# A change to a kernel

A Trainium2 kernel in raw Bass. Each change is traced through the code before it is run; then its result is given, and at the end why.

## The inputs

From the reference program:

~~~python
D_MODEL = 1024
BATCH = 1
SEQ = 128
DEPTH = 1
DEC_BATCH = 1
DEC_SEQ = 512
PAST_LEN = 256
GRID_W = 64
H_Q = 8
H_KV = 2
HD = 128
ROPE_F = HD // 4
ROPE_THETA = 10000.0
Q_BLOCK = 128
D_INNER = 2 * D_MODEL
SSD_P = 64
H_SSD = D_INNER // SSD_P
SSD_G = 8
SSD_N = 128
CONV_K = 5
CHUNK = 128
D_FF = 4 * D_MODEL
ALPHA = (2.0 * DEPTH) ** 0.25
BETA = (8.0 * DEPTH) ** -0.25
EPS = 1e-6
Q_DIM = H_Q * HD
KV_DIM = H_KV * HD
BC_DIM = SSD_G * SSD_N
XBC_DIM = D_INNER + 2 * BC_DIM
DT_DIM = 2 * H_SSD
GATE_DIM = 2 * D_MODEL
IN_DIM = Q_DIM + 2 * KV_DIM + D_INNER + XBC_DIM + DT_DIM + GATE_DIM
SPLIT_IDX = [Q_DIM, Q_DIM + KV_DIM, Q_DIM + 2 * KV_DIM, Q_DIM + 2 * KV_DIM + D_INNER,
             Q_DIM + 2 * KV_DIM + D_INNER + XBC_DIM, Q_DIM + 2 * KV_DIM + D_INNER + XBC_DIM + DT_DIM]
kernel_name = "hybrid_gqa_ssd_diffusion_prefix_step"
~~~

The reference program's inputs, by name, type and shape:

~~~text
x_prompt: float32 [1, 128, 1024]
x_sample: float32 [1, 512, 1024]
cache_k: float32 [1, 1, 256, 2, 128]
cache_v: float32 [1, 1, 256, 2, 128]
state_ssd: float32 [1, 1, 2, 32, 64, 128]
c: float32 [1, 1024]
c_ctx: float32 [1024]
w_mod: float32 [1, 1024, 6144]
b_mod: float32 [1, 6144]
w_in: float32 [1, 1024, 9792]
q_norm: float32 [1, 128]
k_norm: float32 [1, 128]
conv_w: float32 [1, 5, 4096]
conv_b: float32 [1, 4096]
a_log: float32 [1, 2, 32]
dt_bias: float32 [1, 2, 32]
d_skip: float32 [1, 32]
ssd_norm: float32 [1, 2048]
w_attn_o: float32 [1, 1024, 1024]
w_ssd_o: float32 [1, 2048, 1024]
w_out: float32 [1, 1024, 1024]
ln1_g: float32 [1, 1024]
ln1_b: float32 [1, 1024]
w_mlp1: float32 [1, 1024, 4096]
b_mlp1: float32 [1, 4096]
w_mlp2: float32 [1, 4096, 1024]
b_mlp2: float32 [1, 1024]
ln2_g: float32 [1, 1024]
ln2_b: float32 [1, 1024]
~~~

## The kernel

This version passes the check below. Parts that the changes do not touch are left out, as marked.

~~~python
import math
from contextlib import ExitStack, contextmanager
import concourse.bass as bass
from concourse import mybir
F32 = mybir.dt.float32
F32R = mybir.dt.float32r
ACT = mybir.ActivationFunctionType
ALU = mybir.AluOpType
AX = mybir.AxisListType
P = 128
D = 1024
KT = D // P
CTX, LAT, PAST = 128, 512, 256
NT = (CTX + LAT) // P
HQ, HKV, HD = 8, 2, 128
DI = 2 * D
NH, SP_ = 32, 64
NG, NS = 8, 128
R = NH // NG
BC = NG * NS
# ... lines 21 to 23 left out
EPS = 1e-6
SCALE = HD ** -0.5
C_Q = 0
C_Z = HQ * HD + 2 * HKV * HD
C_XBC = C_Z + DI
C_DT = C_XBC + XBC
C_G = C_DT + 2 * NH
TP = CTX + 2 + LAT + 2
HALF = TP // 2
NCONV = CTX + 2 + LAT
BW = 256
K_ID, K_LE, K_GE, K_GT, K_LT, K_ONE, K_COS, K_SIN = (P * n for n in (0, 1, 2, 3, 4, 5, 6, 10))
K_ALL = 14 * P
GRID_W, ROPE_THETA = 64, 10000.0
Q_CONV, Q_CB, Q_SN, Q_B1, Q_BM, Q_C = 0, 160, 192, 208, 240, 288
Q_ALL = 304
def tok(t):
    return 0 if t == 0 else 2 + t * P
def count(sem, step=1, start=0):
    return {"sem": sem, "step": step, "base": start, "k": 0, "round": None, "per": 0}
def value(c, back=0):
    v = c["step"] * (c["base"] + c["k"] - back)
    assert v > 0, "a wait stands where there is something to wait for"
    return v if c["round"] is None else c["round"] * (c["per"] * c["step"]) + v
def step(c, n=1):
    c["k"] += n
    return c["step"]
def due(c, back=0):
    step(c)
    return value(c, back)
def some(c, back=0):
    n = c["base"] + c["k"] - back
    assert c["round"] is None or n > 0, "in a loop every round waits"
    return n > 0
# ... lines 58 to 60 left out
def rounds(eng, n, *counts):
    with eng.Fori(0, n) as i:
        for c, per in counts:
            c["base"], c["k"], c["round"], c["per"] = c["base"] + c["k"], 0, i, per
        yield i
        for c, per in counts:
            assert c["k"] == per, f"{c['sem']}: {c['k']} signals in a round, not {per}"
    for c, per in counts:
        c["base"], c["k"], c["round"] = c["base"] + n * per, 0, None
def build(nc, a, outs):
# ... lines 71 to 85 left out
    with ExitStack() as ctx:
        def sb(n, shape, dt=F32):
            return ctx.enter_context(nc.sbuf_tensor(n, shape, dt))
        def sem(n):
            return ctx.enter_context(nc.semaphore(n))
        raw = sb("raw", [P, 2, KT, BW])
        whi = sb("whi", [P, 2, KT, BW], F32R)
        wlo = sb("wlo", [P, 2, KT, BW], F32R)
        hh = sb("hh", [P, KT, TP], F32R)
        hl = sb("hl", [P, KT, TP], F32R)
        cst = sb("cst", [P, K_ALL])
        colp = sb("colp", [P, Q_ALL])
        siluc = sb("siluc", [P, 2 * KT])
        ssplit = sb("ssplit", [P, KT, 4], F32R)
        modc = sb("modc", [P, 6 * KT, 2])
# ... lines 101 to 105 left out
        mv = sb("mv", [P, NT, 4])
# ... lines 107 to 113 left out
        ident = cst[:, K_ID:K_ID + P]
# ... lines 115 to 127 left out
                                   **{x: y for x, y in zip(names[1:], shape[1:])})
        c0 = Carve()
        xin = c0(NT, D)
# ... lines 131 to 137 stand in the diff
        cvo = c1(2, NCONV)
        cvs = c1(2, NCONV)
        nst = c1(2, NT, P)
# ... lines 141 to 239 left out
        lnr2 = raw[:, 0].rearrange("p (a k) n -> p a (k n)", a=2)
        xq = xo
        acc = ctx.enter_context(nc.psum_tensor("acc", [P, 4, 512], F32))
# ... lines 243 to 250 stand in the diff
            acst_ok acs_out kcr_in kct_out rot_ok
            out_kv zst_out0 zst_out1 gst_out0 gst_out1 qts_out0 qts_out1 score_ready max_ok exp_ok prob_ok
            pv_ready att_hi att_ok att_in av_in
# ... lines 254 to 260 left out
            ff_ok final_ok out_done norm_in g1_in hb_first_out""".split() + [f"mod_in{r}" for r in range(KT)]
        s = {n: ctx.enter_context(nc.semaphore(n)) for n in names}
        OPEN = ("nat_out", "conv_out", "zst_out", "gst_out", "qts_out")
        pair = lambda n: [count(s[n + b], 16, 1 if n in OPEN else 0) for b in "01"]
        W = lambda ap: ap.rearrange("(k p) n -> p k n", p=P)
        w_mod, w_in = W(a["w_mod"][0]), W(a["w_in"][0])
# ... lines 267 to 273 stand in the diff
        U_AO = U_G + 4 * 2 * D // BW
        U_SO = U_AO + KT
        U_OUT = U_SO + KT
# ... lines 277 to 298 left out
                return p // NT if p % NT == NT - 1 else None
            return DI // BW + (p - N_ZP) // 4 if (p - N_ZP) % 4 == 3 else None
        RX, RB, RC = DI // P // 4, BC // P // 4, BC // P // 4
# ... lines 302 to 308 stand in the diff
            sp.dma_start(prow[0:32, 1], cw[P:160]).then_inc(s["rows_in"], 16)
            sp.dma_start(prow[32:64, 1], rows(a["conv_b"])).then_inc(s["rows_in"], 16)
            sp.dma_start(prow[64:80, 1], rows(a["ssd_norm"])).then_inc(s["rows_in"], 16)
            sp.dma_start(prow[80:112, 1], rows(a["b_mlp1"])).then_inc(s["rows_in"], 16)
            sp.dma_start(prow[0:48, 2], rows(a["b_mod"])).then_inc(s["rows_in"], 16)
            sp.dma_start(prow[0:8, 3], a["c_ctx"].rearrange("(c p) -> c p", p=P)).then_inc(s["rows_in"], 16)
# ... lines 315 to 331 stand in the diff
                step(mlo)
            sp.dma_start(wdt, w_in[:, :, C_DT:C_DT + 2 * NH]).then_inc(s["dt_in"], 16)
            sp.dma_start(dtb, a["dt_bias"].rearrange("o a h -> o (a h)")[0].partition_broadcast(P)).then_inc(s["dt_in"], 16)
            sp.dma_start(alg, a["a_log"].rearrange("o a h -> o (a h)")[0].partition_broadcast(P)).then_inc(s["dt_in"], 16)
            with rounds(sp, RX + RB + RC - 1, (raws[0], 1), (raws[1], 1), (mraws[0], 1), (mraws[1], 1),
                        (lo, 2), (mlo, 2)) as i:
# ... lines 338 to 340 left out
                        sp.wait_ge(lo["sem"], value(lo, 2))
                    load(b, w_in[:, :, bass.ds(i * (2 * BW) + (C_XBC + (b + 2) * BW), BW)])
                for b in range(2):
                    step(mlo)
                    sp.wait_ge(mlo["sem"], value(mlo, 2))
                    sp.dma_start(mraw[:, b], w_mod[:, :, bass.ds(i * (2 * BW) + (10 + b) * BW, BW)]).then_inc(mraws[b]["sem"], step(mraws[b]))
# ... lines 347 to 351 left out
                            sp.wait_ge(lo["sem"], value(lo, 2))
# ... lines 353 to 355 left out
                sp.wait_ge(lo["sem"], value(lo, 2))
# ... lines 357 to 359 left out
            sp.dma_start(nrow[:, 0], a["q_norm"][0].partition_broadcast(P)).then_inc(s["norm_in"], 16)
# ... lines 361 to 368 left out
                sp.wait_ge(c["sem"], value(c))
            for c in pair("conv_out"):
                step(c, 2 * 2 * (RB + RC))
                sp.wait_ge(c["sem"], value(c))
# ... lines 373 to 377 left out
                sp.dma_start(flat(bnx[b]), bn_d[c]).then_inc(bnin[b]["sem"], step(bnin[b]))
                sp.dma_start(flat(xs[b]), xs_d[c]).then_inc(xsin[b]["sem"], step(xsin[b]))
# ... lines 380 to 382 left out
                sp.dma_start(ctx_t[b], bct_d[c][:, NG:]).then_inc(ctin[b]["sem"], step(ctin[b]))
# ... lines 384 to 437 left out
                        sp.wait_ge(z["sem"], value(z))
# ... lines 439 to 464 left out
                sp.wait_ge(c["sem"], value(c))
# ... lines 466 to 484 left out
                sp.wait_ge(c["sem"], value(c))
            gat_in = pair("gat_in")
            def gate_in(k):
                sp.dma_start(gat[:, k % 2], g_d[k]).then_inc(gat_in[k % 2]["sem"], step(gat_in[k % 2]))
# ... lines 489 to 502 left out
                    sp.wait_ge(lo["sem"], value(lo, 2))
# ... lines 504 to 511 left out
                sp.wait_ge(c["sem"], value(c))
# ... lines 513 to 520 left out
                        sp.wait_ge(lo["sem"], value(lo, 2))
# ... lines 522 to 533 left out
                    sp.wait_ge(lo["sem"], value(lo, 2))
# ... lines 535 to 539 left out
                        sp.wait_ge(lo["sem"], value(lo, 2))
# ... lines 541 to 544 left out
                        sp.wait_ge(lo["sem"], value(lo, 2))
# ... lines 546 to 549 left out
                        sp.wait_ge(lo["sem"], value(lo, 2))
# ... lines 551 to 557 left out
                    sp.wait_ge(lo["sem"], value(lo, 2))
# ... lines 559 to 562 left out
                    sp.wait_ge(lo["sem"], value(lo, 2))
                load(b % 2, w_2[:, 3 * KT:4 * KT, b * BW:(b + 1) * BW])
            sp.wait_ge(lo["sem"], value(lo, 1))
            sp.dma_start(lnr2[:, 0], a["ln2_g"][0].partition_broadcast(P)).then_inc(s["rows2_in"], 16)
            sp.dma_start(lnr2[:, 1], a["ln2_b"][0].partition_broadcast(P)).then_inc(s["rows2_in"], 16)
            for t in range(NT):
                sp.wait_ge(s["final_ok"], t + 1)
                dst = y_p[0] if t == 0 else y_s[0, (t - 1) * P:t * P]
# ... lines 571 to 573 left out
        def _(po):
# ... lines 575 to 577 left out
            turned, silu = count(s["turned_free"]), count(s["conv_silu"])
            step(turned)
            def store_turned(u, dst):
                po.wait_ge(turned["sem"], due(turned))
                po.dma_start(dst, nst[:, u]).then_inc(nat_out[u]["sem"], step(nat_out[u]))
            def store_conv(u, g):
                po.wait_ge(silu["sem"], due(silu))
                to = bct_d[:, :, g]
                po.dma_start(to[0], cvs[:, u, 0:P]).then_inc(conv_out[u]["sem"], step(conv_out[u]))
                po.dma_start(to[1:NT].rearrange("c p o t -> p c (o t)"),
                                                cvs[:, u, 2 + P:NCONV].rearrange("p (c t) -> p c t", t=P)).then_inc(conv_out[u]["sem"], step(conv_out[u]))
# ... lines 589 to 605 left out
                    po.wait_ge(copied["sem"], due(copied))
                    po.dma_start(qkt_d[h], qts[:, h % 2]).then_inc(qo[h % 2]["sem"], step(qo[h % 2]))
# ... lines 608 to 617 left out
            po.wait_ge(free["sem"], value(free))
# ... lines 619 to 637 left out
                            po.wait_ge(free["sem"], value(free))
                            po.dma_start(z_d.rearrange("t p c -> p t c")[:, part, b * BW:(b + 1) * BW],
                                         zst[:, part]).then_inc(z["sem"], step(z))
# ... lines 641 to 643 left out
                        po.wait_ge(free["sem"], value(free))
                        po.dma_start(g_d[u], gst[:, u % 2]).then_inc(go[u % 2]["sem"], step(go[u % 2]))
# ... lines 646 to 650 left out
            for d, buf in ((0, hF), (1, hB)):
                dst = out_st[0, 0, d].rearrange("(j h) q n -> (h q) j n", h=2)
# ... lines 653 to 673 left out
                po.wait_ge(free["sem"], due(free))
                po.dma_start(m1_d[n], ast[:, n % 2]).then_inc(ao[n % 2]["sem"], step(ao[n % 2]))
            for c in ao:
                po.wait_ge(c["sem"], value(c))
# ... lines 678 to 686 left out
        def _(pe):
            lo, ready, free = count(s["lo_done"]), count(s["acc_ready"]), count(s["acc_free"])
            mlo, mod_used = count(s["mod_lo_done"]), count(s["mod_used"])
            turned, tfree, silu = count(s["turned"]), count(s["turned_free"]), count(s["conv_silu"])
            mcopied = count(s["mod_copied"])
            def mul(out, l, r, first=True, last=True):
                return pe.matmul(out, l, r, start=first, stop=last)
            pe.wait_ge(s["rows_in"], 16 * 9)
            for j, n, q in ((0, P, Q_CONV), (1, 112, P), (2, 48, Q_BM), (3, 16, Q_C)):
                last = pe.transpose(tp[:, 0, q:q + n], prow[0:n, j], ident[0:n, 0:n])
            last.then_inc(s["rows_turned"], 1)
            def mod_block(wh, wl, out):
                for k in range(KT):
                    last_k = k == KT - 1
                    if last_k:
                        mul(out[0:2], ssplit[:, k, 0:2], wl[:, k], False, False)
                    last = mul(out, ssplit[:, k], wh[:, k], k == 0, last_k)
                    if not last_k:
                        mul(out[0:2], ssplit[:, k, 0:2], wl[:, k], False, False)
                return last
            def mod_columns(out, rows, n):
                for j in range(n):
# ... lines 709 to 744 stand in the diff
                    step(free)
                    if some(free, 2):
                        pe.wait_ge(free["sem"], value(free, 2))
                    for k in range(KT):
                        for m, w in ((mh, whi), (mh, wlo), (ml, whi)):
                            last = mul(acc[:, 2 * u, 0:BW], m[:, k, tok(t):tok(t) + P], w[:, slot, k],
                                       k == 0 and w is whi and m is mh, k == KT - 1 and m is ml)
                    last.then_inc(ready["sem"], step(ready))
            def turn_tile(n):
                pe.wait_ge(silu["sem"], due(silu))
                step(tfree)
                if some(tfree, 1):
                    pe.wait_ge(tfree["sem"], value(tfree, 1))
                for t in range(NT):
# ... lines 759 to 769 stand in the diff
                    pe.wait_ge(mlo["sem"], due(mlo))
                    mod_block(mwh[:, b], mwl[:, b], tp[0:4, 2, b * BW:(b + 1) * BW]).then_inc(mod_used["sem"], step(mod_used))
                if turning:
                    turn_tile(3)
                pe.wait_ge(mrows["sem"], due(mrows))
                step(mcopied)
# ... lines 776 to 787 stand in the diff
            pe.wait_ge(s["dt_dve"], 1)
            pe.wait_ge(mcopied["sem"], value(mcopied))
            pe.wait_ge(tfree["sem"], value(tfree))
            for k in range(KT):
                for w, m in ((wdh, hh), (wdh, hl), (wdl, hh)):
# ... lines 793 to 800 left out
                        pe.wait_ge(lo["sem"], due(lo))
                        n_block(b, mh, ml)
            def qkv_block(n):
                pe.wait_ge(lo["sem"], due(lo))
                n_block(n % 2, hh, hl)
            turned, tfree = count(s["qk_turned"]), count(s["qk_copied"])
            def turn_heads(n):
                pe.wait_ge(s["rot_ok"], n + 1)
                step(tfree, 2)
                if some(tfree, 2):
                    pe.wait_ge(tfree["sem"], value(tfree, 2))
                for h in range(2):
                    for t in range(NT):
                        dst = tp[:, 2 * h + 1, 0:P] if t == 0 else tp[:, 2 * h, (t - 1) * P:t * P]
                        last = pe.transpose(dst, rot[:, n % 2, t, h * HD:(h + 1) * HD], ident)
                    last.then_inc(turned["sem"], step(turned))
# ... lines 817 to 843 left out
            pe.wait_ge(tfree["sem"], value(tfree))
# ... lines 845 to 853 left out
            last.then_inc(turned["sem"], step(turned))
            step(tfree)
            pieces = count(s["acc_ready"])
            def z_tile(p):
                slot, t, u = p // NT % 2, p % NT, p % 2
                if t == 0:
                    pe.wait_ge(lo["sem"], due(lo))
                step(free)
                pe.wait_ge(free["sem"], value(free, 2))
# ... lines 863 to 866 left out
                last.then_inc(ready["sem"], step(ready))
            def gate_piece(n):
                unit, half = n // 2, n % 2
                slot, sub = unit // 2 % 2, unit % 2
                if n % 4 == 0:
                    pe.wait_ge(lo["sem"], due(lo))
                step(free)
                pe.wait_ge(free["sem"], value(free, 2))
# ... lines 875 to 879 left out
                last.then_inc(ready["sem"], step(ready))
# ... lines 881 to 892 left out
                pe.wait_ge(btin["sem"], due(btin))
                pe.wait_ge(ctin[b]["sem"], due(ctin[b]))
                if some(qok):
                    pe.wait_ge(qok["sem"], value(qok))
                for g in range(NG):
                    last = mul(tp[:, g // 4, (g % 4) * P:(g % 4 + 1) * P], btx[:, g], ctx_t[b][:, g])
                last.then_inc(cbr["sem"], step(cbr))
# ... lines 900 to 902 left out
                        pe.wait_ge(hbin[q // 2]["sem"], due(hbin[q // 2]))
                    step(car)
                    if some(car, 1):
                        pe.wait_ge(car["sem"], value(car, 1))
                else:
                    if some(stc):
                        pe.wait_ge(stc["sem"], value(stc))
# ... lines 910 to 924 left out
                last.then_inc(quad["sem"], step(quad))
# ... lines 926 to 930 left out
                        pe.wait_ge(xd["sem"], due(xd))
                    states(q, b, sbk, c)
                pe.wait_ge(m_ok["sem"], due(m_ok))
# ... lines 934 to 936 left out
                        pe.wait_ge(qok["sem"], value(qok, 2))
# ... lines 938 to 940 left out
                last.then_inc(grp["sem"], step(grp))
# ... lines 942 to 945 left out
            pe.wait_ge(tfree["sem"], value(tfree))
            products(0)
            pe.wait_ge(bnin[0]["sem"], due(bnin[0]))
# ... lines 949 to 953 left out
            pe.wait_ge(qok["sem"], value(qok))
            pe.wait_ge(stc["sem"], value(stc))
# ... lines 956 to 960 left out
                        pe.wait_ge(h0c["sem"], value(h0c, 2))
# ... lines 962 to 964 left out
                    last.then_inc(h0t["sem"], step(h0t))
# ... lines 966 to 974 left out
                        pe.wait_ge(bnin[j % 2]["sem"], due(bnin[j % 2]))
                    pe.wait_ge(xwo["sem"], due(xwo))
                    step(bfree)
                    if some(bfree, 2):
                        pe.wait_ge(bfree["sem"], value(bfree, 2))
# ... lines 980 to 982 left out
                    last.then_inc(bst["sem"], step(bst))
# ... lines 984 to 986 left out
                    pe.wait_ge(bfree["sem"], value(bfree))
                    pe.wait_ge(h0c["sem"], value(h0c))
                b = (c + 1) % 2
                products(b)
                pe.wait_ge(bnin[b]["sem"], due(bnin[b]))
# ... lines 992 to 995 left out
            pe.wait_ge(free["sem"], value(free))
            pe.wait_ge(qok["sem"], value(qok))
# ... lines 998 to 1007 left out
                        pe.wait_ge(expd["sem"], value(expd, 2))
# ... lines 1009 to 1015 left out
                        pe.wait_ge(expd["sem"], value(expd, 2))
                    for r in range(R):
                        last = mul(acc[:, 2 * u, r * P:(r + 1) * P], qT[:, R * g + r, LAT:], qT[:, HQ + g, LAT:])
                last.then_inc(score["sem"], step(score))
# ... lines 1020 to 1170 left out
        def _(act):
# ... lines 1172 to 1175 left out
            def split_hi(slot):
                act.wait_ge(raws[slot]["sem"], due(raws[slot]))
                act.activation(whi[:, slot], raw[:, slot], ACT.Copy).then_inc(hi["sem"], step(hi))
            var, dev = count(s["var_ok"]), count(s["dev_ok"])
            def roots(ap):
                act.wait_ge(var["sem"], due(var))
                act.activation(ap, ap, ACT.Sqrt).then_inc(dev["sem"], step(dev))
            def out_of_acc(dst, src, func):
                act.wait_ge(ready["sem"], due(ready))
                act.activation(dst, src, func).then_inc(free["sem"], step(free))
            act.wait_ge(s["rows_turned"], 1)
            act.wait_ge(s["turned_free"], 1)
            act.activation(siluc[:], tp[:, 0, Q_C:Q_C + 2 * KT], ACT.Silu).then_inc(steps["sem"], step(steps))
# ... lines 1189 to 1223 stand in the diff
            nat_out, conv_out = pair("nat_out"), pair("conv_out")
            step(tfree)
            def evacuate(n):
                act.wait_ge(padded["sem"], due(padded))
                out_of_acc(xpad[:, n % 2, 2:2 + TP].rearrange("p (a b) -> p a b", a=2),
                           acc[:, 2 * (n % 2):2 * (n % 2) + 2, 0:HALF], ACT.Copy)
            def smooth(n, stored):
# ... lines 1231 to 1234 left out
                act.activation(cvs[:, n % 2], cvo[:, n % 2], ACT.Silu).then_inc(silu["sem"], step(silu))
            def turned_out(n):
                act.wait_ge(turned["sem"], due(turned))
# ... lines 1238 to 1240 left out
                act.activation(nst[:, n % 2, 0], tp[:, 1, 0:P], ACT.Copy)
                act.activation(nst[:, n % 2, 1:NT].rearrange("p t c -> p (t c)"), tp[:, 0], ACT.Copy).then_inc(tfree["sem"], step(tfree))
            mraws = pair("mraw_in")
            def split_mod_hi(b):
                act.wait_ge(mraws[b]["sem"], due(mraws[b]))
# ... lines 1246 to 1252 stand in the diff
                    if n % 2 == 0:
                        split_mod_hi(n // 2)
                    else:
                        split_hi(n // 2)
                    if turning and n:
# ... lines 1258 to 1265 stand in the diff
            padded = count(s["conv_ok"])
# ... lines 1267 to 1273 stand in the diff
                xbc_round(True, False)
            with rounds(act, RB, *every, *turning, *storing):
                xbc_round(True, True)
            with rounds(act, RC, *every, *storing):
                xbc_round(False, True)
            act.wait_ge(s["dt_in"], 48)
            act.activation(wdh[:], wdt, ACT.Copy).then_inc(s["dt_act"], 1)
            act.activation(alg, alg, ACT.Exp).then_inc(steps["sem"], step(steps))
            act.wait_ge(s["dt_pe"], 1)
            act.activation(dtt.rearrange("p (a b) -> p a b", a=2), tp[0:2 * NH, 0:2, 0:HALF], ACT.Copy).then_inc(s["dt_act"], 1)
# ... lines 1284 to 1286 left out
            def heads_out(n):
                for h in range(2):
# ... lines 1289 to 1292 left out
                    act.activation(qts[:, h, 0:LAT], tp[:, 2 * h], ACT.Copy).then_inc(qc["sem"], step(qc))
# ... lines 1294 to 1300 left out
            def decays_in(n):
                c, g = n // NG, n % NG
                src = acs_d[:, c, R * g:R * g + R].rearrange("d r t -> d (r t)").partition_broadcast(P)
# ... lines 1304 to 1434 left out
            def exps(n):
# ... lines 1436 to 1439 left out
                if n < N_SCORE:
                    sc = acc[:, 2 * u:2 * u + 2].rearrange("p a b -> p (a b)")[:, 0:LAT + PAST]
                    act.activation(pr[:, u], sc, ACT.Exp, bias=sm[:, u, 0:1], scale=SCALE,
                                             accum_out=sm[:, u, 4:5]).then_inc(ex["sem"], step(ex))
                else:
                    for r in range(R):
                        last = act.activation(pr[:, u, r * P:(r + 1) * P], acc[:, 2 * u, r * P:(r + 1) * P], ACT.Exp,
                                              bias=sm[:, u, r:r + 1], scale=SCALE, accum_out=sm[:, u, 4 + r:5 + r])
# ... lines 1448 to 1512 left out
            half, msum, mhi = count(s["w_half"]), count(s["merge_sum"]), count(s["merge_hi"])
# ... lines 1514 to 1543 left out
            def modulate(t):
# ... lines 1545 to 1549 left out
                for k in range(ks.stop):
                    last = act.activation(hft[:, t % 2, k], turned_at(t, k), ACT.Identity,
                                          bias=modc[:, 3 * KT + k, m:m + 1], scale=modc[:, 4 * KT + k, m:m + 1])
# ... lines 1553 to 1592 left out
        def _(dve):
# ... lines 1594 to 1596 left out
            def do(ins):
                ins.then_inc(dv["sem"], step(dv))
                dve.wait_ge(dv["sem"], value(dv))
            def split_lo(slot):
                dve.wait_ge(hi["sem"], due(hi))
                dve.tensor_tensor(wlo[:, slot], raw[:, slot], whi[:, slot].bitcast(F32), ALU.subtract).then_inc(lo["sem"], step(lo))
            def over(ap, *shape):
                return ap.unsqueeze(len(ap.shape)).broadcast_to([P, *shape])
# ... lines 1605 to 1607 left out
            dve.wait_ge(s["rows_turned"], 1)
            dve.tensor_copy(colp[:], tp[:, 0, 0:Q_ALL]).then_inc(s["turned_free"], 1)
            dve.wait_ge(s["turned_free"], 1)
            var, dev = count(s["var_ok"]), count(s["dev_ok"])
            def statistics(t, src):
                for j in range(2):
                    last = dve.bn_stats(st6[:, t, j], src[:, j * 512:(j + 1) * 512])
                do(last)
                do(dve.bn_aggr(mv[:, t, 0:2], st6[:, t, 0:2].rearrange("p a b -> p (a b)")))
            def gathered(t):
                do(dve.bn_aggr(mv[:, t, 0:2], st6[:, t].rearrange("p a b -> p (a b)")))
            def deviations():
                dve.tensor_scalar(mv[:, :, 2], mv[:, :, 1], EPS, None, ALU.add).then_inc(var["sem"], step(var))
                inverses()
            def inverses():
                dve.wait_ge(dev["sem"], due(dev))
                do(dve.reciprocal(mv[:, :, 2], mv[:, :, 2]))
                do(dve.scalar_tensor_tensor(mv[:, :, 3], mv[:, :, 0], -1.0, mv[:, :, 2], ALU.mult, ALU.mult))
# ... lines 1626 to 1628 left out
            def normed(t, dst, src):
                return dve.tensor_scalar(dst, src, mv[:, t, 2:3], mv[:, t, 3:4], ALU.mult, ALU.add)
            dve.wait_ge(s["cond_hi"], 1)
            dve.tensor_tensor(ssplit[:, :, 2:4], siluc[:].rearrange("p (c k) -> p k c", k=KT),
                              ssplit[:, :, 0:2].bitcast(F32), ALU.subtract).then_inc(s["cond_lo"], 1)
            mhi, mlo = count(s["mod_hi_done"]), count(s["mod_lo_done"])
# ... lines 1635 to 1672 stand in the diff
                o, x = cvo[:, n % 2], xpad[:, n % 2]
                step(silu)
                if some(silu, 2):
                    dve.wait_ge(silu["sem"], value(silu, 2))
                do(dve.tensor_scalar(o, x[:, 0:NCONV], w(0), colp[:, bass.ds(ct + Q_CB, 1)], ALU.mult, ALU.add))
                for t in range(1, TAPS):
                    ins = dve.scalar_tensor_tensor(o, x[:, t:t + NCONV], w(t), o, ALU.mult, ALU.add)
# ... lines 1680 to 1686 stand in the diff
                    convolve(n, i * 4 + n)
                    if n % 2 == 1:
                        split_lo(n // 2)
                    else:
                        split_mod_lo(mwl[:, n // 2], mraw[:, n // 2], mwh[:, n // 2])
                dve.wait_ge(mcols["sem"], due(mcols))
                dst = modc[:, bass.ds(i * 4 + 2 * KT, 4)]
                bias = colp[:, bass.ds(i * 4 + (Q_BM + 2 * KT), 4)]
                parts = tp[:, 3, 0:16].rearrange("p (b c) -> p b c", c=4)
                do(dve.tensor_tensor(dst, parts[:, :, 0:2], over(bias, 4, 2), ALU.add))
                dve.tensor_tensor(dst, dst, parts[:, :, 2:4], ALU.add).then_inc(cmod["sem"], step(cmod))
            dve.wait_ge(cmod["sem"], value(cmod))
            dve.tensor_scalar(modc[:, 4 * KT:5 * KT], modc[:, 4 * KT:5 * KT], 1.0, None, ALU.add).then_inc(s["modc_ok"], 1)
            dve.wait_ge(s["dt_in"], 48)
            dve.wait_ge(s["dt_act"], 1)
            dve.tensor_tensor(wdl[:], wdt, wdh[:].bitcast(F32), ALU.subtract).then_inc(s["dt_dve"], 1)
# ... lines 1703 to 1706 left out
            def squared(n):
# ... lines 1708 to 1711 left out
                dve.tensor_scalar(msf, msf, 1.0 / HD, EPS, ALU.mult, ALU.add).then_inc(var["sem"], step(var))
                split_lo(n % 2)
            def rotated(n):
# ... lines 1715 to 1733 left out
                dve.tensor_tensor(rot[:, n % 2, 1:NT], q[:, 1:NT], t5[:, 1:NT], ALU.add).then_inc(s["rot_ok"], 1)
# ... lines 1735 to 1740 left out
            squared(0)
            dve.wait_ge(s["dt_act"], 3)
            do(dve.tensor_tensor(dts[:], dtu[:, 2], dtu[:, 1], ALU.add))
# ... lines 1744 to 1750 stand in the diff
            dve.wait_ge(s["dt_act"], 5)
            dve.wait_ge(s["dt_act"], 4)
            dve.tensor_tensor(dta[:], tp[:, 1, 0:NT * 2 * NH].rearrange("p (t h) -> p t h", t=NT), dtu[:, 1], ALU.subtract)
            do(dve.tensor_reduce(kmx, dtu[:, 1], AX.X, ALU.max))
            dve.tensor_tensor(dta[:], dta[:], over(kmx, NT, 2 * NH), ALU.add)
# ... lines 1756 to 1918 left out
            def maxima(n):
                u = n % 2
                dve.wait_ge(score["sem"], due(score))
                if n < N_SCORE:
                    sc = acc[:, 2 * u:2 * u + 2].rearrange("p a b -> p (a b)")[:, 0:LAT + PAST]
                    do(dve.tensor_reduce(sm[:, u, 8:9], sc, AX.X, ALU.max))
                    dve.tensor_scalar(sm[:, u, 0:1], sm[:, u, 8:9], -SCALE, None, ALU.mult).then_inc(mx["sem"], step(mx))
                else:
                    sc = acc[:, 2 * u].rearrange("p (r t) -> p r t", r=R)
# ... lines 1928 to 1939 left out
            def att_lower(h):
                dve.wait_ge(ahi["sem"], due(ahi))
                if h < HQ:
                    cols = (slice(h, h + 1), slice(CTX + 2, NCONV))
                    src = tp[:, 2 + h % 2].unsqueeze(1)
                else:
                    cols = (slice(R * (h - HQ), R * (h - HQ) + R), slice(0, CTX))
                    src = tp[:, 2 + h % 2].rearrange("p (r t) -> p r t", r=R)
# ... lines 1948 to 2010 left out
            gbo, msum, mhi, mok = count(s["gb_ok"]), count(s["merge_sum"]), count(s["merge_hi"]), count(s["merge_ok"])
# ... lines 2012 to 2153 left out
def kernel(**inputs):
# ... lines 2155 to 2165 left out
    consts = np.concatenate([p.astype(np.float32) for p in parts] + [table(cos, cos), table(-sin, sin)], 1).astype(np.float32)
# ... lines 2167 to 2176 left out
~~~

## The check

Each version is built for the chip and then run in the instruction-level simulator with its race detector on. The run must end, and the outputs must be finite and agree with the reference within bounds. A version can fail by a data race, a semaphore race, a deadlock, NaN or inf, wrong values, a read of memory that it has not written, or a refusal by the build. The simulator fills memory that was never written with NaN and refuses most reads of bytes that still belong to an earlier tile.

## Change 1, to the kernel above

~~~diff
--- before.py
+++ after.py
@@ -131,7 +131,6 @@
         prow = c0(4, P)
         hf = c0(2, TP)
         mod0 = c0(KT, KT, BW)
-        mrow0 = mod0[0:4, 0].rearrange("p k n -> p (k n)")
         c1 = Carve()
         mraw = c1(2, KT, BW)
         xpad = c1(2, TP + 2)
@@ -243,8 +242,9 @@
         tp = ctx.enter_context(nc.psum_tensor("tp", [P, 4, 512], F32))
         pair_of = lambda n: (acc if n % 4 < 2 else tp)[:, 2 * (n % 2):2 * (n % 2) + 2]
         turned_at = lambda t, k: (tp[:, 2 * (t % 2) + k // 4] if t < NT - 1 else acc[:, 1 + 2 * (k // 4)])[:, (k % 4) * P:(k % 4 + 1) * P]
-        modp = tp[:, 2, 0:8 * KT].rearrange("p (b c) -> p b c", c=4)
-        names = """rows_in rows_turned x_in xn_ok hi_of_h h_ok modc_ok mod_used mod_hi_done mod_lo_done
+        modp = lambda p: acc[:, p, 0:8].rearrange("p (m b c) -> p m b c", m=2, c=2)
+        x_bank = lambda k: (tp[:, 2 * (k % 2)], tp[:, 2 * (k % 2) + 1, 0:P])
+        names = """rows_in rows_turned x_in xn_ok x_turned x_free0 x_free1 hi_of_h h_ok modc_ok mod_used mod_hi_done mod_lo_done
             mod_rows mod_cols cond_hi cond_lo raw_in0 raw_in1 mraw_in0 mraw_in1 hi_done lo_done w_half
             acc_ready acc_free dve_step act_step conv_ok conv_silu turned turned_free nat_out0 nat_out1
             conv_out0 conv_out1 dt_in dt_dve dt_act dt_pe
@@ -267,7 +267,7 @@
         w_ao, w_so, w_out = W(a["w_attn_o"][0]), W(a["w_ssd_o"][0]), W(a["w_out"][0])
         w_1, w_2 = W(a["w_mlp1"][0]), W(a["w_mlp2"][0])
         block = ctx.enter_context(nc.Block())
-        U_XBC = KT
+        U_XBC = 0
         U_QKV = U_XBC + 2 * XBC // BW
         U_Z = U_QKV + 6 * NT
         U_G = U_Z + DI // BW * NT
@@ -302,7 +302,7 @@
         NKC = PAST // P
         @block.sync
         def _(sp):
-            sp.dma_start(cst[:], a["consts"]).then_inc(s["rows_in"], 16)
+            sp.dma_start(cst[:, 0:K_COS], a["consts"][:, 0:K_COS]).then_inc(s["rows_in"], 16)
             cw = a["conv_w"][0].rearrange("t (c p) -> (t c) p", p=P)
             rows = lambda ap: ap.rearrange("o (c p) -> (o c) p", p=P)
             sp.dma_start(prow[:, 0], cw[0:P]).then_inc(s["rows_in"], 16)
@@ -315,17 +315,20 @@
             sp.dma_start(prow[8:16, 3], rows(a["c"])).then_inc(s["rows_in"], 16)
             raws, mraws = pair("raw_in"), pair("mraw_in")
             lo, mlo = count(s["lo_done"]), count(s["mod_lo_done"])
-            step(mlo, KT)
             def load(slot, src):
                 sp.dma_start(raw[:, slot], src).then_inc(raws[slot]["sem"], step(raws[slot]))
             sp.dma_start(mod0[:, 0], w_mod[:, :, 0:BW]).then_inc(s["mod_in0"], 16)
             sp.dma_start(xin[:, 0], a["x_prompt"][0]).then_inc(s["x_in"], 16)
             sp.dma_start(xin[:, 1:NT], a["x_sample"][0].rearrange("(t p) d -> p t d", p=P)).then_inc(s["x_in"], 16)
-            for r in range(1, KT):
-                sp.dma_start(mod0[:, r], w_mod[:, :, r * BW:(r + 1) * BW]).then_inc(s[f"mod_in{r}"], 16)
-            for b in range(2):
-                load(b, w_in[:, :, C_XBC + b * BW:C_XBC + (b + 1) * BW])
-                step(lo)
+            def mod_in(*rs):
+                for r in rs:
+                    sp.dma_start(mod0[:, r], w_mod[:, :, r * BW:(r + 1) * BW]).then_inc(s[f"mod_in{r}"], 16)
+            mod_in(4, 1, 5)
+            load(0, w_in[:, :, C_XBC:C_XBC + BW])
+            mod_in(2, 6, 3, 7)
+            load(1, w_in[:, :, C_XBC + BW:C_XBC + 2 * BW])
+            step(lo, 2)
+            sp.dma_start(cst[:, K_COS:], a["consts"][:, K_COS:]).then_inc(s["norm_in"], 16)
             sp.wait_ge(s["h_ok"], KT)
             for b in range(2):
                 sp.dma_start(mraw[:, b], w_mod[:, :, (8 + b) * BW:(9 + b) * BW]).then_inc(mraws[b]["sem"], step(mraws[b]))
@@ -709,36 +712,39 @@
                     last = mul(out[:, j], rows[0:4, j * P:(j + 1) * P], ident[0:4, 0:4])
                 return last
             pe.wait_ge(s["cond_lo"], 1)
-            for r in range(KT):
-                pe.wait_ge(mlo["sem"], due(mlo))
-                mod_block(whi[:, r % 2], wlo[:, r % 2], acc[0:4, r // 2, r % 2 * BW:(r % 2 + 1) * BW]).then_inc(mod_used["sem"], step(mod_used))
-            pe.wait_ge(s["mod_rows"], 1)
-            mod_columns(modp, mrow0, 2 * KT).then_inc(s["mod_cols"], 1)
-            def turn_x(src, ok, n):
-                pe.wait_ge(s[ok], n)
+            for p in range(KT // 2):
+                for m in range(2):
+                    r = p + m * KT // 2
+                    pe.wait_ge(s[f"mod_in{r}"], 16)
+                    for b in range(2):
+                        for k in range(KT):
+                            last = mul(modp(p)[:, m, b], mod0[:, r, k, b * P:(b + 1) * P],
+                                       siluc[:].rearrange("p (c k) -> p k c", k=KT)[:, k], k == 0, k == KT - 1)
+                    last.then_inc(mod_used["sem"], step(mod_used))
+                if p == 0:
+                    pe.wait_ge(s["xn_ok"], NT)
+                for k in (2 * p, 2 * p + 1):
+                    if p:
+                        pe.wait_ge(s[f"x_free{k % 2}"], p)
+                    late, early = x_bank(k)
+                    for t in range(NT):
+                        last = pe.transpose(late[:, (t - 1) * P:t * P] if t else early, xin[:, t, k * P:(k + 1) * P], ident)
+                    last.then_inc(s["x_turned"], 1)
+            def t_pass(slot, sub, u, mh, ml, k0=0, first=True, end=True, rows=None):
                 for k in range(KT):
-                    step(free)
-                    if some(free, 2):
-                        pe.wait_ge(free["sem"], value(free, 2))
-                    u = k % 2
-                    for t in range(NT):
-                        dst = acc[:, 2 * u + 1, 0:P] if t == 0 else acc[:, 2 * u, (t - 1) * P:t * P]
-                        last = pe.transpose(dst, src[:, t, k * P:(k + 1) * P], ident)
-                    last.then_inc(ready["sem"], step(ready))
-            turn_x(xin, "xn_ok", NT)
-            def t_pass(slot, sub, u, mh, ml, k0=0, first=True, end=True):
-                for k in range(KT):
+                    if rows is not None:
+                        pe.wait_ge(rows, k + 1)
                     for w, m in ((whi, mh), (whi, ml), (wlo, mh)):
                         for half in range(2):
                             last = mul(acc[:, 2 * u + half, 0:HALF], w[:, slot, k, sub * P:(sub + 1) * P],
                                        m[:, k0 + k, half * HALF:(half + 1) * HALF],
                                        first and k == 0 and w is whi and m is mh, end and k == KT - 1 and w is wlo)
                 return last
-            def t_unit(slot, sub, u, mh, ml):
+            def t_unit(slot, sub, u, mh, ml, rows=None):
                 step(free)
                 if some(free, 2):
                     pe.wait_ge(free["sem"], value(free, 2))
-                t_pass(slot, sub, u, mh, ml).then_inc(ready["sem"], step(ready))
+                t_pass(slot, sub, u, mh, ml, rows=rows).then_inc(ready["sem"], step(ready))
             def n_block(slot, mh, ml):
                 for t in range(NT):
                     u = (NT * slot + t) % 2
@@ -759,11 +765,11 @@
                     dst = tp[:, 1, 0:P] if t == 0 else tp[:, 0, (t - 1) * P:t * P]
                     last = pe.transpose(dst, cvs[:, n % 2, tok(t):tok(t) + P], ident)
                 last.then_inc(turned["sem"], step(turned))
-            def xbc_round(turning):
+            def xbc_round(turning, begun=True):
                 for n in range(4):
                     if n % 2 == 0:
                         pe.wait_ge(lo["sem"], due(lo))
-                    t_unit(n // 2, n % 2, n % 2, hh, hl)
+                    t_unit(n // 2, n % 2, n % 2, hh, hl, s["h_ok"] if n == 0 and not begun else None)
                     if turning and n:
                         turn_tile(n - 1)
                 for b in range(2):
@@ -776,12 +782,12 @@
                 pe.wait_ge(mcopied["sem"], value(mcopied, 1))
                 out = tp[:, 3, 0:16].rearrange("p (b c) -> p b c", c=4)
                 mod_columns(out, mrow, 4).then_inc(mcols["sem"], step(mcols))
-            mrows, mcols = count(s["mod_rows"], 1, 1), count(s["mod_cols"], 1, 1)
-            pe.wait_ge(s["h_ok"], KT)
+            mrows, mcols = count(s["mod_rows"]), count(s["mod_cols"])
             step(tfree)
-            step(mcopied)
+            step(mcopied, KT // 2)
             every = [(lo, 2), (ready, 4), (free, 4), (mlo, 2), (mod_used, 2), (mcopied, 1), (mrows, 1), (mcols, 1)]
-            with rounds(pe, RX + RB, *every, (turned, 4), (tfree, 4), (silu, 4)):
+            xbc_round(True, False)
+            with rounds(pe, RX + RB - 1, *every, (turned, 4), (tfree, 4), (silu, 4)):
                 xbc_round(True)
             with rounds(pe, RC, *every):
                 xbc_round(False)
@@ -1189,35 +1195,25 @@
             act.wait_ge(steps["sem"], value(steps))
             act.activation(ssplit[:, :, 0:2], siluc[:].rearrange("p (c k) -> p k c", k=KT), ACT.Copy).then_inc(s["cond_hi"], 1)
             mhi, mod_used = count(s["mod_hi_done"]), count(s["mod_used"])
-            for r in range(KT):
-                act.wait_ge(s[f"mod_in{r}"], 16)
-                step(mod_used)
-                if some(mod_used, 2):
-                    act.wait_ge(mod_used["sem"], value(mod_used, 2))
-                act.activation(whi[:, r % 2], mod0[:, r], ACT.Copy).then_inc(mhi["sem"], step(mhi))
-                if r == NT:
-                    roots(mv[:, :, 2])
-            act.wait_ge(mod_used["sem"], value(mod_used))
-            act.activation(mrow0, acc[0:4].rearrange("p a b -> p (a b)"), ACT.Copy).then_inc(s["mod_rows"], 1)
-            def modulated(buf, hi_ok, lo_ok, sc, sh):
-                h, l = count(s[hi_ok]), count(s[lo_ok])
-                for k in range(KT):
-                    u = k % 2
-                    act.wait_ge(ready["sem"], due(ready))
-                    step(l)
-                    if some(l, 2):
-                        act.wait_ge(l["sem"], value(l, 2))
-                    for m, (dst, src) in enumerate(((buf[:, u, 0:CTX], acc[:, 2 * u + 1, 0:CTX]),
-                                                    (buf[:, u, CTX + 2:NCONV], acc[:, 2 * u, 0:LAT]))):
-                        last = act.activation(dst, src, ACT.Identity, bias=modc[:, sh * KT + k, m:m + 1],
-                                              scale=modc[:, sc * KT + k, m:m + 1])
-                    last.then_inc(free["sem"], step(free))
-                    act.wait_ge(free["sem"], value(free))
-                    act.activation(hh[:, k], buf[:, u], ACT.Copy).then_inc(h["sem"], step(h))
-            act.wait_ge(s["mod_copied"], 1)
+            step(mod_used, KT)
+            roots(mv[:, :, 2])
             act.wait_ge(s["pad_ok"], 1)
-            modulated(hf, "hi_of_h", "h_ok", 1, 0)
-            split_hi(0)
+            for p in range(KT // 2):
+                k = 2 * p
+                act.wait_ge(s["mod_copied"], p + 1)
+                act.wait_ge(s["x_turned"], k + 1)
+                if p:
+                    act.wait_ge(s["h_ok"], k - 1)
+                late, early = x_bank(k)
+                for m, (dst, src) in enumerate(((hf[:, 0, 0:CTX], early), (hf[:, 0, CTX + 2:NCONV], late))):
+                    last = act.activation(dst, src, ACT.Identity, bias=modc[:, k, m:m + 1], scale=modc[:, KT + k, m:m + 1])
+                last.then_inc(s["x_free0"], 1)
+                act.wait_ge(s["x_free0"], p + 1)
+                act.activation(hh[:, k], hf[:, 0], ACT.Copy).then_inc(s["hi_of_h"], 1)
+                act.wait_ge(s["x_free1"], p + 1)
+                act.activation(hh[:, k + 1], hf[:, 1], ACT.Copy).then_inc(s["hi_of_h"], 1)
+                if p == 1:
+                    split_hi(0)
             split_hi(1)
             conv, silu = count(s["conv_ok"]), count(s["conv_silu"])
             turned, tfree = count(s["turned"]), count(s["turned_free"])
@@ -1246,7 +1242,7 @@
                 step(mod_used)
                 act.wait_ge(mod_used["sem"], value(mod_used, 2))
                 act.activation(mwh[:, b], mraw[:, b], ACT.Copy).then_inc(mhi["sem"], step(mhi))
-            mrows, mrow_used = count(s["mod_rows"], 1, 1), count(s["mod_cols"], 1, 1)
+            mrows = count(s["mod_rows"])
             def xbc_round(turning, stored):
                 for n in range(4):
                     evacuate(n)
@@ -1258,8 +1254,6 @@
                         turned_out(n - 1)
                     smooth(n, stored)
                 act.wait_ge(mod_used["sem"], value(mod_used))
-                step(mrow_used)
-                act.wait_ge(mrow_used["sem"], value(mrow_used, 1))
                 act.activation(mrow, tp[0:4, 2], ACT.Copy).then_inc(mrows["sem"], step(mrows))
                 if turning:
                     turned_out(3)
@@ -1267,7 +1261,7 @@
             step(conv, 2)
             act.wait_ge(s["h_ok"], KT)
             every = [(ready, 4), (free, 4), (hi, 2), (raws[0], 1), (raws[1], 1), (conv, 4), (padded, 4), (silu, 4),
-                     (mraws[0], 1), (mraws[1], 1), (mhi, 2), (mod_used, 2), (mrows, 1), (mrow_used, 1)]
+                     (mraws[0], 1), (mraws[1], 1), (mhi, 2), (mod_used, 2), (mrows, 1)]
             turning = [(turned, 4), (tfree, 4), (nat_out[0], 2), (nat_out[1], 2)]
             storing = [(conv_out[0], 4), (conv_out[1], 4)]
             with rounds(act, RX, *every, *turning):
@@ -1635,38 +1629,39 @@
             def split_mod_lo(dst, src, upper):
                 dve.wait_ge(mhi["sem"], due(mhi))
                 dve.tensor_tensor(dst, src, upper.bitcast(F32), ALU.subtract).then_inc(mlo["sem"], step(mlo))
-            for r in range(KT):
-                split_mod_lo(wlo[:, r % 2], mod0[:, r], whi[:, r % 2])
-                if r == 0:
-                    dve.wait_ge(s["x_in"], 32)
-                if r < NT:
-                    statistics(r, xin[:, r])
-                if r == NT - 1:
-                    dve.tensor_scalar(mv[:, :, 2], mv[:, :, 1], EPS, None, ALU.add).then_inc(var["sem"], step(var))
-                if r == NT:
-                    inverses()
+            dve.wait_ge(s["x_in"], 32)
+            for t in range(NT):
+                statistics(t, xin[:, t])
+            deviations()
             for t in range(NT):
                 normed(t, xin[:, t], xin[:, t]).then_inc(s["xn_ok"], 1)
-            dve.wait_ge(s["mod_cols"], 1)
-            shift = modc[:, 0:2 * KT]
-            do(dve.tensor_tensor(shift, modp[:, :, 0:2], over(colp[:, Q_BM:Q_BM + 2 * KT], 2 * KT, 2), ALU.add))
-            do(dve.tensor_tensor(shift, shift, modp[:, :, 2:4], ALU.add))
-            dve.tensor_scalar(modc[:, KT:2 * KT], modc[:, KT:2 * KT], 1.0, None, ALU.add).then_inc(s["mod_copied"], 1)
-            def split_h(buf, hi_ok, lo_ok):
-                h = count(s[hi_ok])
-                for k in range(KT):
-                    dve.wait_ge(h["sem"], due(h))
-                    dve.tensor_tensor(hl[:, k], buf[:, k % 2], hh[:, k].bitcast(F32), ALU.subtract).then_inc(s[lo_ok], 1)
-            split_h(hf, "hi_of_h", "h_ok")
-            split_lo(0)
+            def lower_h(k):
+                dve.wait_ge(s["hi_of_h"], k + 1)
+                dve.tensor_tensor(hl[:, k], hf[:, k % 2], hh[:, k].bitcast(F32), ALU.subtract).then_inc(s["h_ok"], 1)
+            for p in range(KT // 2):
+                k = 2 * p
+                bias = lambda n: over(colp[:, Q_BM + n:Q_BM + n + 2], 2, 2)
+                dve.wait_ge(s["mod_used"], k + 2)
+                dve.tensor_tensor(modc[:, k:k + 2], modp(p)[:, 0], bias(k), ALU.add)
+                dve.scalar_tensor_tensor(modc[:, KT + k:KT + k + 2], modp(p)[:, 1], 1.0, bias(KT + k),
+                                         ALU.add, ALU.add).then_inc(s["mod_copied"], 1)
+                dve.wait_ge(s["mod_copied"], p + 1)
+                dve.wait_ge(s["x_turned"], k + 2)
+                late, early = x_bank(k + 1)
+                for m, (dst, src) in enumerate(((hf[:, 1, 0:CTX], early), (hf[:, 1, CTX + 2:NCONV], late))):
+                    last = dve.tensor_scalar(dst, src, modc[:, KT + k + 1, m:m + 1], modc[:, k + 1, m:m + 1], ALU.mult, ALU.add)
+                last.then_inc(s["x_free1"], 1)
+                lower_h(k)
+                lower_h(k + 1)
+                if p == 1:
+                    split_lo(0)
             split_lo(1)
             conv = count(s["conv_ok"])
-            dve.wait_ge(s["acc_free"], KT)
             for u in range(2):
                 dve.memset(xpad[:, u, 0:2], 0.0).then_inc(conv["sem"], step(conv))
             silu = count(s["conv_silu"])
-            cmod, mcols = count(s["mod_copied"]), count(s["mod_cols"], 1, 1)
-            step(cmod)
+            cmod, mcols = count(s["mod_copied"]), count(s["mod_cols"])
+            step(cmod, KT // 2)
             def convolve(n, ct):
                 dve.wait_ge(free["sem"], due(free))
                 w = lambda t: colp[:, bass.ds(ct + (Q_CONV + t * 32), 1)]
@@ -1680,7 +1675,6 @@
                     if t < TAPS - 1:
                         do(ins)
                 ins.then_inc(conv["sem"], step(conv))
-            step(free, KT)
             with rounds(dve, RX + RB + RC, (free, 4), (conv, 4), (hi, 2), (lo, 2), (dv, 17), (cmod, 1),
                         (mcols, 1), (mhi, 2), (mlo, 2)) as i:
                 for n in range(4):
@@ -1744,7 +1738,7 @@
             do(dve.tensor_scalar(dtu[:, 0], dts[:], 1e-37, None, ALU.max))
             do(dve.tensor_tensor(dta[:], dts[:], mid(alg), ALU.mult))
             dve.tensor_scalar(dta[:], dta[:], -1.0, None, ALU.mult).then_inc(s["dt_dve"], 1)
-            dve.wait_ge(s["norm_in"], 32)
+            dve.wait_ge(s["norm_in"], 48)
             rotated(0)
             squared(1)
             rotated(1)
~~~

### Trace

1. The hunks in order.
 - `mrow0` goes. `modp(p)` becomes `acc[:, p, 0:8]`, and `x_bank(k)` names tp banks 0,1 (even k) or 2,3 (odd k). Semaphores x_turned, x_free0 and x_free1 are new.
 - `U_XBC` becomes 0.
 - SP: `cst` is loaded in two parts, the second on norm_in; the mod0 loads are reordered; `step(mlo, KT)` goes.
 - PE: fp32 products go straight to columns, x transposes are interleaved, `t_pass` gains `rows`, and the first xbc round is unrolled.
 - ACT: the split of mod0 goes, even k of h is modulated here, and the `mrow_used` wait goes.
 - DVE: statistics, modc per pair, odd k of h; the acc_free wait and `step(free, KT)` go; norm_in waits for 48.

2. Product mapping. For p=0, r is 0 and 4; for p=3, 3 and 7. Block r holds column tiles 2r and 2r+1, so m=0 gives shift tiles k, k+1 and m=1 gives tiles 8+k, 9+k, matching `modc[:, k:k+2]` and `modc[:, KT + k:KT + k + 2]`. Each output is [128,2], stationary `mod0[:, r, k, b*P:...]`, moving a [128,2] view of `siluc`, all fp32 in SBUF. Four groups share bank p, each with its own start. Does a later start spoil an earlier sum? The Trainium skill's PSUM page says first_mm clears bits, not data, and each group ends before the next begins, so the sums stand.

3. Inputs of that product. PE waits for cond_lo, which follows DVE's read of `siluc`, itself after ACT's cond_hi. `pe.wait_ge(s[f"mod_in{r}"], 16)` covers each mod0 block, including r=0, loaded separately. `ident` lies below K_COS, loaded under rows_in, waited for at 16*9.

4. DVE arithmetic. `bias(k)` is [P,2] widened to [P,2,2], as are `modp(p)[:, 0]` and the modc slice. The second instruction gives (product+1)+bias, the old scale value. One PSUM tensor input each, so both are legal. DVE then waits for `mod_copied` p+1 before using them as pointer scalars; the first write precedes the signalling one in the strict FIFO, whose next operation does not start until the pipe empties.

5. tp banks. The opening row transposes use bank 0, read for `siluc` and `colp`; cond_lo follows both reads. At p=1, PE waits x_free0>=1 for k=2 and x_free1>=1 for k=3; at p=3, 3 and 3. ACT reads 0,1 and DVE reads 2,3, each signalling after its last read. No collision.

6. hf slots. ACT rewrites hf[:,0] at k=2 after h_ok>=1 (lower_h(0) done), at k=4 after 3, at k=6 after 5: exactly the previous reader. DVE rewrites hf[:,1] at p=1 after its own lower_h(1), which waited hi_of_h>=2, so ACT's copy is finished. ACT waits x_free1>=p+1 before reading it. hh[:, k] reaches DVE through hi_of_h, incremented in k order by ACT alone.

7. Pads of hf. ACT keeps the pad_ok wait, and DVE's reads follow ACT's copies. DVE's writes to hf[:,1] have no pad_ok ahead: xn_ok depends on `roots`, which stands before that wait. Would the padding writer touch columns 0:128 or 130:642? That writer is left out. DVE's printed writes exclude the pad columns; no printed line shows an overlap, and none rules it out.

8. acc reuse. The first `t_unit` waits for no free and writes banks 0 and 1. DVE reads bank 1 only at p=1. Is h_ok>=1 enough? It covers only bank 0. However, PE first waits lo_done>=1, and `split_lo(0)` stands at the end of DVE's p=1, after the modp(1) read. Banks 2,3 are written at n=1, after rows reached h_ok 8. Both reads are ordered.

9. Progress. DVE's split_lo(0) needs ACT's split_hi(0), placed after ACT's p=1 copies, which need x_free1 of 2, already given by DVE. ACT p=2 needs mod_copied 3, which DVE gives after split_lo(0). PE's x transposes need only x_free. No cycle here; split_hi/lo(1) follow likewise.

10. First xbc round and tp. After n=0, h_ok=8 covers DVE's tp reads and, through hi_of_h 7, ACT's. turn_tile, mod_block and `mod_columns` therefore meet idle banks.

11. Counts. mod_copied starts at 4 on PE and DVE; PE's first back-one wait is 4. mod_used starts at 8 on ACT: waits of 7 and 8, then 10 before the mrow copy. mlo and mhi lose eight on every printed user. mod_rows and mod_cols start at 0 everywhere printed. free loses eight on PE, ACT and DVE, matching U_XBC=0. Unrolled PE plus RX+RB-1=5, then RC=2, is 8 rounds, and DVE also runs 8. In-loop free starts at base 4, so the back-two wait is positive. dv remains 16+1=17.

12. Removed mrow_used wait. Can ACT overwrite mrow while PE's transposes still read it? In round i+1 ACT waits for that round's mod_used, attached to mod_block matmuls queued after round i's mod_columns. The TensorE page has MATMULs complete in program order, so the reads are over.

13. Overlaid memory. mraw loads wait h_ok 8. DVE's xpad memset follows its mod_used 8, x_turned 8 and hi_of_h 8, covering mod0, xin and ACT's hf reads, so dropping acc_free loses no order. ACT's evacuations wait h_ok 8.

14. Second part of cst. The two norm loads plus this one make 48, and `rotated(0)` waits for all three. Other users of the cos table or of norm_in are in left-out lines.

15. Weighing. No printed line yields a fault. The riskiest access is the reuse of acc bank 1 by the first xbc unit, closed by lo_done from `split_lo(0)` at p=1. What stays open is the extent of the unseen pad write against DVE's hf[:,1]. The forecast is a pass.

Verdict before the run: it passes the check (chance of passing: 77 in 100).

### Result

The version passed the check. It also gave the right result on a Trainium2 chip.

## Why change 1 passed

A near version failed with a data race:

~~~text
PsumBankConflict: PSUM bank conflict (core 0): PE WRITE(acc) and the earlier DVE READ(acc) both use PSUM bank 3, partitions 0-31, and nothing orders them: the earlier instruction is DVE instruction #29 and engine PE is only synchronized with DVE instructions through #27.
[cut]
~~~

From that version to this one:

~~~diff
--- before.py
+++ after.py
@@ -243,5 +243,5 @@
         pair_of = lambda n: (acc if n % 4 < 2 else tp)[:, 2 * (n % 2):2 * (n % 2) + 2]
         turned_at = lambda t, k: (tp[:, 2 * (t % 2) + k // 4] if t < NT - 1 else acc[:, 1 + 2 * (k // 4)])[:, (k % 4) * P:(k % 4 + 1) * P]
-        modp = acc[:, 3, 0:4 * KT].rearrange("p (b c) -> p b c", c=2)
+        modp = lambda p: acc[:, p, 0:8].rearrange("p (m b c) -> p m b c", m=2, c=2)
         x_bank = lambda k: (tp[:, 2 * (k % 2)], tp[:, 2 * (k % 2) + 1, 0:P])
         names = """rows_in rows_turned x_in xn_ok x_turned x_free0 x_free1 hi_of_h h_ok modc_ok mod_used mod_hi_done mod_lo_done
@@ -714,9 +714,10 @@
             pe.wait_ge(s["cond_lo"], 1)
             for p in range(KT // 2):
-                for r in (p, p + KT // 2):
+                for m in range(2):
+                    r = p + m * KT // 2
                     pe.wait_ge(s[f"mod_in{r}"], 16)
-                    for c in (2 * r, 2 * r + 1):
+                    for b in range(2):
                         for k in range(KT):
-                            last = mul(modp[:, c], mod0[:, r, k, c % 2 * P:(c % 2 + 1) * P],
+                            last = mul(modp(p)[:, m, b], mod0[:, r, k, b * P:(b + 1) * P],
                                        siluc[:].rearrange("p (c k) -> p k c", k=KT)[:, k], k == 0, k == KT - 1)
                     last.then_inc(mod_used["sem"], step(mod_used))
@@ -1642,6 +1643,6 @@
                 bias = lambda n: over(colp[:, Q_BM + n:Q_BM + n + 2], 2, 2)
                 dve.wait_ge(s["mod_used"], k + 2)
-                dve.tensor_tensor(modc[:, k:k + 2], modp[:, k:k + 2], bias(k), ALU.add)
-                dve.scalar_tensor_tensor(modc[:, KT + k:KT + k + 2], modp[:, KT + k:KT + k + 2], 1.0, bias(KT + k),
+                dve.tensor_tensor(modc[:, k:k + 2], modp(p)[:, 0], bias(k), ALU.add)
+                dve.scalar_tensor_tensor(modc[:, KT + k:KT + k + 2], modp(p)[:, 1], 1.0, bias(KT + k),
                                          ALU.add, ALU.add).then_inc(s["mod_copied"], 1)
                 dve.wait_ge(s["mod_copied"], p + 1)
~~~

The place most likely to break is the overlap of PE's next products with DVE's reading of the previous ones. Before the products of step p+1, PE waits only for `s[f"mod_in{r}"]`; its wait on `x_free` stands after them. So nothing orders them behind DVE's reads of step p, including `scalar_tensor_tensor(modc[:, KT + k:KT + k + 2], modp(p)[:, 1], ...)`.

`modp = lambda p: acc[:, p, 0:8]...` makes that order unnecessary: PE writes bank p+1 while DVE reads bank p. The near version's `modp = acc[:, 3, 0:4 * KT]` kept every step's columns in bank 3. Its message names a PE write and DVE read #29 there, with PE synchronized only through #27. The pair is likely a product of step 1 against one of step 0's bias reads. Disjoint columns do not help: by the PSUM page, two engines conflict per bank × quadrant.

The banks are next used by the first xbc round. Banks 0 and 1 wait for the first `lo_done`, from `split_lo(0)` at `p == 1`, behind DVE's reads of both. Banks 2 and 3 come at n=1, after `pe.wait_ge(rows, k + 1)` has reached 8.

The trace in hindsight. Step 8 carries most of the pass: it closes the reuse of acc. Step 2 records "bank p", but no step tests PE's products of p+1 against DVE's reads of p, the near version's fault.

Step 4 is false in "whose next operation does not start until the pipe empties": the VectorE page says an operation that is not held starts earlier, and that DRAIN is no data-visibility fence. The `mod_copied` wait on the later instruction protects the scalars; the page reports that either a semaphore or one intervening operation removes the stale read.

Step 7's "have no pad_ok ahead" holds only at p = 0: DVE's later writes to hf[:,1] follow `lower_h(0)`, whose `hi_of_h` wait stands behind ACT's `pad_ok` wait. Step 9's "need only x_free" leaves out the `xn_ok` wait at p = 0, which closes no cycle.

Steps 7 and 14 rested on left-out lines. The pass settles, for the check, the pad write against hf[:,1] and the later users of the cos table.

To carry over. When PE results are drained by VectorE in steps while PE runs ahead, check for each step whether PE's next write falls in the PSUM bank and quadrant still being read, even at other columns. Then find the wait that orders the bank's next reuse.
